# A change to a kernel

A Trainium2 kernel in raw Bass. Each change is traced through the code before it is run; then its result is given, and at the end why.

## The inputs

From the reference program:

~~~python
D_MODEL = 1024
BATCH = 1
SEQ = 1024
DEPTH = 1
DEC_BATCH = 1
DEC_SEQ = 64
PAST_LEN = 512
CHUNK = 64
N_META = 16
HEAD_DIM = 64
R_HEADS = 8
R_WIDTH = R_HEADS * HEAD_DIM
DECAY_LORA = 64
AAA_LORA = 64
GATE_LORA = 128
R_COLS = 3 * R_WIDTH + DECAY_LORA + AAA_LORA + GATE_LORA
LNX_EPS = 64e-5
A_HEADS = 8
A_KV_HEADS = 2
A_GROUP = A_HEADS // A_KV_HEADS
A_WIDTH = A_HEADS * HEAD_DIM
A_KV_WIDTH = A_KV_HEADS * HEAD_DIM
WINDOW = 128
WIN_CHUNKS = WINDOW // CHUNK
SCALE = HEAD_DIM ** -0.5
N_BUCKETS = 32
MAX_DISTANCE = 128
MIX_WIDTH = R_WIDTH + A_WIDTH
IN_COLS = R_COLS + A_WIDTH + 2 * A_KV_WIDTH
D_FF = 4 * D_MODEL
NORM_EPS = 1e-6
NEG = -1e30
kernel_name = 'hymba_rwkv7_swa_sink_stream_step'
~~~

The reference program's inputs, by name, type and shape:

~~~text
x_prompt: float32 [1, 1024, 1024]
x_sample: float32 [1, 64, 1024]
state_wkv: float32 [1, 1, 8, 64, 64]
state_shift: float32 [1, 1, 1, 1792]
cache_win_k: float32 [1, 1, 128, 2, 64]
cache_win_v: float32 [1, 1, 128, 2, 64]
cache_meta_k: float32 [1, 1, 16, 2, 64]
cache_meta_v: float32 [1, 1, 16, 2, 64]
meta_tokens: float32 [16, 1024]
rel_bias: float32 [32, 8]
norm1: float32 [1, 1024]
w_in: float32 [1, 1024, 2560]
mu_shift: float32 [1, 1792]
w0: float32 [1, 512]
w2: float32 [1, 64, 512]
a0: float32 [1, 512]
a2: float32 [1, 64, 512]
g2: float32 [1, 128, 512]
k_k: float32 [1, 512]
k_a: float32 [1, 512]
r_k: float32 [1, 8, 64]
lnx_w: float32 [1, 512]
lnx_b: float32 [1, 512]
q_norm: float32 [1, 64]
k_norm: float32 [1, 64]
attn_sink: float32 [1, 8]
attn_out_norm: float32 [1, 512]
w_out: float32 [1, 1024, 1024]
norm2: float32 [1, 1024]
w_up: float32 [1, 1024, 4096]
w_down: float32 [1, 4096, 1024]
~~~

## The kernel

This version passes the check below. Parts that the changes do not touch are left out, as marked.

~~~python
from contextlib import ExitStack
import numpy as np
import concourse.bass as bass
from concourse import mybir
F32 = mybir.dt.float32
F32R = mybir.dt.float32r
ALU = mybir.AluOpType
ACT = mybir.ActivationFunctionType
AX_X = mybir.AxisListType.X
P = 128
D_MODEL, SEQ, N_META, DEC_SEQ = 1024, 1024, 16, 64
HD = 64
PAD = 48
T = PAD + N_META + SEQ + DEC_SEQ
NT = T // P
S0 = T - DEC_SEQ
KT = D_MODEL // P
RT = 14
QT = 4
NU = 20
K_AT, V_AT = 18, 19
GROUPS = [(PAD, 384 - PAD), (384, 384), (768, 384)]
KEPT = [(64, 320), (384, 384), (768, 384)]
# ... lines 24 to 33 left out
    def __init__(self, sem, per=1):
        self.sem, self.per = sem, per
    def n(self, step, k=0):
        return step * self.per + (k + 1)
def build_program(nc, i, o):
    with ExitStack() as whole:
        used = []
        def sem(name, per=1):
# ... lines 42 to 47 left out
        def sb(name, shape, dt=F32, ctx=whole, side="left"):
            return ctx.enter_context(nc.sbuf_tensor(name, shape, dt, side=side))
        ident = sb("ident", [P, P])
# ... lines 51 to 54 left out
        last_p = sb("last_p", [P, 2, RT])
        w_stage = sb("w_stage", [P, 2, KT, P])
        bank = [whole.enter_context(nc.psum_tensor(f"bank{b}", [P, 512], F32)) for b in range(8)]
        projected = whole.enter_context(ExitStack())
        proj = sb("proj", [P, NU, T], F32, projected)
# ... lines 60 to 80 left out
def phase_project(nc, i, o, s):
    sem, sb, proj, ident, ones_bd, par, eps = (s[k] for k in "sem sb proj ident ones_bd par eps".split())
    w_stage, bank, col, last_p = (s[k] for k in "w_stage bank col last_p".split())
    with ExitStack() as ctx:
# ... lines 85 to 120 left out
        with nc.Block() as block:
# ... lines 122 to 334 left out
            def _(pe):
                def turn(t):
                    pe.wait_ge(x_scaled.sem, x_scaled.n(t))
                    if t >= 2:
                        pe.wait_ge(x_gained.sem, x_gained.n(t - 2, 1))
                    for k in range(KT):
                        mm = pe.transpose(bank[4 + 2 * (t % 2) + k // 4][:, P * (k % 4):P * (k % 4) + P],
                                          x_scl[t % 2][:, P * k:P * k + P], ident[:])
                    mm.then_inc(x_turned.sem, 1)
# ... lines 344 to 390 left out
def phase_heads(nc, i, o, s):
    sem, sb, proj, ident, ones_bd, par, eps = (s[k] for k in "sem sb proj ident ones_bd par eps".split())
    bank, col, w_stage = s["bank"], s["col"], s["w_stage"]
    with ExitStack() as ctx:
# ... lines 395 to 402 left out
        ARs = [AR0, AR1]
# ... lines 404 to 409 left out
        kst, ksm, vmt = buf("kst", [P, 2, 144]), buf("ksm", [P, 80]), buf("vmt", [64, 4, 64])
        Tr, Qm = buf("Tr", [P, 2, 4, 64]), buf("Qm", [P, 4, P])
        Hb, Hs, Lg = buf("Hb", [P, 4, 64]), buf("Hs", [P, 4, 64]), buf("Lg", [P, 4, 145])
        g2, wa, centre = buf("g2s", [P, 512]), s["wa"], buf("centre", [P, P])
        Ha, Hp = buf("Ha", [P, 4, 64]), buf("Hp", [P, 4, 64])
# ... lines 415 to 423 left out
class Setup:
    def __init__(self, i, o, s, v):
        self.i, self.o, self.s, self.v = i, o, s, v
        sem = s["sem"]
        self.masks_in, self.gate_in, self.meta_in, self.sink_in, self.zeroed = (
            sem(n) for n in "masks_in gate_in meta_in sink_in zeroed".split())
        self.st_in, self.ck_in, self.st_t, self.st_c, self.last_c, self.kv_t, self.kv_c, self.outs, self.weighted = (
            sem(n) for n in "states_in ck_in st_t st_c last_c kv_t kv_c kv_outs weighted".split())
        flat = lambda ap: ap.rearrange("p a b -> p (a b)")
        self.kvo = v["ys"][:], v["yq"][:]
        self.last_rows = self.kvo[0][0:2 * RT, 384:512]
        self.states = flat(v["AZ"][0:64])[:, 0:512]
        self.ck = flat(v["X"][0:80])[:, 0:P]
        self.sink8 = v["Qm"][:, 0, 0:8]
    def sync(self, sp):
        i, v = self.i, self.v
        for dst, src, done in ((v["reset"][:], "c_reset", self.masks_in), (v["tri"][:], "c_tri", self.masks_in),
                               (v["lvl"][:], "c_lvl", self.masks_in), (v["id2"][:], "c_id2", self.masks_in),
                               (v["g2"][:], "g2", self.gate_in)):
            sp.dma_start(dst, i[src]).then_inc(done.sem, 16)
# ... lines 444 to 447 left out
        sp.wait_ge(self.kv_c.sem, self.kv_c.n(1))
# ... lines 449 to 452 left out
    def stores(self, sp):
        o = self.o
        for b in range(2):
            sp.wait_ge(self.kv_c.sem, self.kv_c.n(b))
# ... lines 457 to 461 left out
        sp.wait_ge(self.last_c.sem, self.last_c.n(0))
        for b, name in enumerate(("shift_p", "shift_s")):
            sp.dma_start(o[name].rearrange("a b c (r d) -> (a b c r) d", d=P), self.last_rows[RT * b:RT * b + RT, :]).then_inc(self.outs.sem, 16)
    def gpsimd(self, pool):
        pool.memset(self.v["tiny"][:], 1e-35).then_inc(self.zeroed.sem, 1)
        pool.memset(self.v["Ha"][:], 0.0).then_inc(self.zeroed.sem, 1)
# ... lines 468 to 474 left out
    def weights(self, dve):
        ident, ones_bd, col = (self.s[k] for k in "ident ones_bd col".split())
        for p in range(4):
            dve.tensor_scalar(self.v["rk_bd"][:, p], ones_bd[:], col("rk", p), None, ALU.mult)
        dve.scalar_tensor_tensor(out=self.v["centre"][:], in0=ones_bd[:], scalar=-1.0 / HD, in1=ident[:],
# ... lines 480 to 485 left out
    def loads(self, act):
        i, o = self.i, self.o
        act.dma_start(self.states, i["wkv"].rearrange("h i j -> i h j")).then_inc(self.st_in.sem, 16)
        act.dma_start(self.ck[0:16], i["cmk"]).then_inc(self.ck_in.sem, 16)
        act.dma_start(self.ck[16:80], i["ck"][64:128]).then_inc(self.ck_in.sem, 16)
        for name, src in (("wk_s", "ck"), ("wv_s", "cv")):
            act.dma_start(o[name].rearrange("a b t k d -> (a b t) (k d)")[0:64], i[src][64:128]).then_inc(self.outs.sem, 16)
    def scalar(self, act):
        v, bank = self.v, self.s["bank"]
# ... lines 495 to 525 stand in the diff
        self.full = [sem(f"bank_full{b}").sem for b in range(8)]
        self.read = [sem(f"bank_read{b}").sem for b in range(8)]
        self.where = dict(SCHEDULE)
        self.index, count = {}, [1] * 8
        for step in range(-2, NT + 1):
            for name, b in SCHEDULE:
                if name[-2:] == "''":
                    there = step < NT - 2
                elif name == "asq":
                    there = step == NT - 1
                elif name[-1] == "'":
                    there = -1 <= step < NT - 1
                elif name[-1] == "^" or name in SKIPPED:
                    there = 1 <= step < NT + (name[-1] == "^")
                else:
                    there = 0 <= step < NT
# ... lines 542 to 548 left out
    def read_of(self, name):
        return self.read[self.where[name]]
    def before(self, name, step):
        return self.index[name, step]
    def nth(self, name, step):
        return self.index[name, step] + 1
def tile_heads(nc, s, v, setup, outp, i, o):
    sem, proj, ident, ones_bd, eps, bank, col = (s[k] for k in "sem proj ident ones_bd eps bank col".split())
    tri, lvl, reset, id2, wa, g2, bias, rk_bd, centre, tiny = (
        v[k] for k in "tri lvl reset id2 wa g2 bias rk_bd centre tiny".split())
    ARs, Bt, Kt, bh, kh, Z2, L2, enL, SQ, KE, BB, RK, elc = (v[k] for k in "ARs Bt Kt bh kh Z2 L2 enL SQ KE BB RK elc".split())
    AZ, btok, ktok, vtok, Ab, Ak, X, XT, P5, Xs, XTs, Pm, WU = (
        v[k] for k in "AZ btok ktok vtok Ab Ak X XT P5 Xs XTs Pm WU".split())
    Tr, Qm, Ha, Hb, Hs, Hp, ys, yq = (v[k] for k in "Tr Qm Ha Hb Hs Hp ys yq".split())
    kst, vtk, vmt, vms, ksm, Lg, Pr, Pq, PT, PTm, nm, sm = (v[k] for k in "kst vtk vmt vms ksm Lg Pr Pq PT PTm nm sm".split())
# ... lines 564 to 570 left out
    yq_ok, yrs, yg_ok, yb_ok = (sem(n) for n in "yq_ok yrs yg_ok yb_ok".split())
# ... lines 572 to 583 left out
    def attends(j, e):
        return j + e > 0
# ... lines 586 to 599 left out
    v_in = lambda j: proj[:, 8:12, cols(j)]
    against_r = lambda M, j: M[:, 1 + j % 2]
    LAST = NT - 1
    with nc.Block() as block:
        @block.tensor
        def _(pe):
# ... lines 606 to 628 left out
            def turn(j, name, src):
                pe.wait_ge(f.read_of(name), f.before(name, j))
                for p in range(4):
                    mm = pe.transpose(out(name)[:, P * p:P * p + P], src[:, p], ident[:])
                mm.then_inc(full(name), 1)
            def turn_hats(j):
                pe.wait_ge(bh_ok.sem, bh_ok.n(j))
                turn(j, "tr_b", bh[:])
                pe.wait_ge(kh_ok.sem, kh_ok.n(j))
                turn(j, "tr_k", kh[:])
# ... lines 639 to 651 left out
            def level_p(j, l):
                name = f"p{l}"
                pe.wait_ge(x_ok.sem, x_ok.n(j, l - 1))
                pe.wait_ge(f.read_of(name), f.before(name, j))
                for h in range(8):
                    for i in range(4):
                        x = X[square[i], h, within[i]] if l == 1 else Xs[square[i], h]
                        mm = pe.matmul(out(name)[square[i], 32 * h:32 * h + 32], Ab[square[i], 0, h, within[i]], x, start=True, stop=True)
                mm.then_inc(full(name), 1)
            def level_t(j, l):
                name = f"t{l}"
                pe.wait_ge(f.read_of(f"p{l}"), f.nth(f"p{l}", j))
                if l > 1:
                    pe.wait_ge(f.read_of(f"t{l - 1}"), f.nth(f"t{l - 1}", j))
                pe.wait_ge(f.read_of(name), f.before(name, j))
                for h in range(8):
                    for i in range(4):
                        xt = XT[square[i], h, within[i]] if l == 1 else XTs[square[i], h]
                        mm = pe.matmul(out(name)[square[i], 32 * h:32 * h + 32], Pm[square[i], h], xt, start=True, stop=True)
                mm.then_inc(full(name), 1)
            def corner_p(j):
                pe.wait_ge(x_ok.sem, x_ok.n(j, 4))
                pe.wait_ge(f.read_of("p5"), f.before("p5", j))
                for h in range(8):
                    for e in range(2):
                        first, second = square[2 * e], square[2 * e + 1]
# ... lines 678 to 693 left out
            def scores(j, e):
                if not attends(j, e):
                    return
                pe.wait_ge(kst_ok.sem, kst_ok.n(j))
                if j == LAST and e == 1:
                    pe.wait_ge(cache_k.sem, cache_k.n(0))
                for kv in range(2):
                    name = f"s{e}{'ab'[kv]}"
                    pe.wait_ge(f.read_of(name), f.before(name, j))
                for r in range(2):
                    for half in range(2):
                        for kv in range(2):
                            name = f"s{e}{'ab'[kv]}"
                            mm = pe.matmul(out(name)[chunk[half], 144 * r:144 * r + 144], proj[chunk[kv], 14 + 2 * r + half, cols(j, 64, 64 * e)],
                                           kst[chunk[kv], e], start=True, stop=True)
                            if r == 1 and half == 1:
                                mm.then_inc(full(name), 1)
# ... lines 711 to 777 left out
            def transfers(j):
                pe.wait_ge(f.read_of("tr_b"), f.nth("tr_b", j))
                pe.wait_ge(f.read_of("tr_k"), f.nth("tr_k", j))
# ... lines 781 to 802 left out
            def read_state(j, e, H):
                pe.wait_ge(f.read_of(f"q{e}"), f.nth(f"q{e}", j))
                for p in range(4):
                    for hp in range(2):
                        mm = pe.matmul(out(f"y{e}")[chunk[hp], 256 + 64 * p:320 + 64 * p], H[chunk[hp], p], Qm[chunk[hp], p, chunk[e]],
                                       start=False, stop=p == 3, skip_group_check=True)
                mm.then_inc(full(f"y{e}"), 1)
            def out_centre(j, at):
                pe.wait_ge(f.read_of("y1"), f.nth("y1", j))
                pe.wait_ge(f.read_of("y0"), f.nth("y0", j))
                pe.wait_ge(f.read_of("cen^"), f.before("cen^", at))
                pe.matmul(out("cen^")[:], centre[:], ys[:], start=True, stop=True).then_inc(full("cen^"), 1)
            def out_var(j, at):
                pe.wait_ge(yq_ok.sem, yq_ok.n(j))
                pe.wait_ge(f.read_of("var^"), f.before("var^", at))
                pe.matmul(out("var^")[:], ones_bd[:], yq[:], start=True, stop=True).then_inc(full("var^"), 1)
            def out_gate(j, at):
                pe.wait_ge(f.read_of("gate^"), f.before("gate^", at))
                for p in range(4):
                    mm = pe.matmul(out("gate^")[:, P * p:P * p + P], g2[:, P * p:P * p + P], proj[:, 13, cols(j)], start=True, stop=True)
                mm.then_inc(full("gate^"), 1)
# ... lines 824 to 830 left out
            def step(j):
                first, last = j == 0, j == LAST
                level_p(j, 1)
                if not first:
                    out_centre(j - 1, j)
# ... lines 836 to 872 stand in the diff
                    pairs_b(j + 1)
                H1 = Hs if last else Hb
                if not first:
                    pe.wait_ge(f.read_of("st1"), f.nth("st1", j - 1))
                state_step(j, 0, Ha)
                if not last:
                    pairs_k(j + 1)
                read_state(j, 0, Ha)
                if j + 2 <= LAST:
                    prep_z(j + 2)
                if not last:
                    pe.wait_ge(f.read_of("st0"), f.nth("st0", j))
# ... lines 885 to 897 left out
            pe.wait_ge(setup.st_c.sem, setup.st_c.n(0))
# ... lines 899 to 902 left out
            for j in range(NT):
                step(j)
            pe.wait_ge(f.read_of("st0"), f.nth("st0", LAST))
            outp.recurrent(pe, 0)
            out_centre(LAST, NT)
            outp.attention(pe, 0)
            turn_probs(LAST, 1)
            out_var(LAST, NT)
            pe.wait_ge(f.read_of("st1"), f.nth("st1", LAST))
            outp.recurrent(pe, 1)
            out_gate(LAST, NT)
            outp.attention(pe, 1)
            attend(LAST, 1)
            pe.wait_ge(f.read_of("y1"), f.nth("y1", LAST))
            pe.wait_ge(f.read_of("y0"), f.nth("y0", LAST))
            for b, H in ((3, Hp), (7, Ha)):
# ... lines 919 to 924 stand in the diff
            outp.tile(pe, 3)
            pe.wait_ge(f.read_of("gate^"), f.nth("gate^", NT))
            outp.tile(pe, 4)
            outp.squared(pe, 2)
            pe.wait_ge(hp_c.sem, hp_c.n(1))
            outp.tensor(pe)
        @block.sync
        def _(sp):
            setup.sync(sp)
            for name in ("zw''", "za''"):
                sp.wait_ge(f.full_of(name), f.nth(name, LAST - 2))
            outp.fetch(sp, 0)
            sp.wait_ge(kst_ok.sem, kst_ok.n(LAST))
            outp.fetch(sp, 1)
            sp.wait_ge(f.full_of("gate^"), f.nth("gate^", LAST))
# ... lines 940 to 944 left out
            sp.wait_ge(f.full_of("q1"), f.nth("q1", LAST))
# ... lines 946 to 950 left out
        def _(act):
# ... lines 952 to 958 left out
            def sig_exp(j):
                z = Z2[:].rearrange("p a b -> p (a b)")
                act.wait_ge(f.read_of("zw''"), f.nth("zw''", j - 2))
                act.wait_ge(f.read_of("za''"), f.nth("za''", j - 2))
# ... lines 963 to 978 left out
            def norm_log(j):
                act.wait_ge(f.full_of("kk'"), f.nth("kk'", j - 1))
                act.activation(SQ[:], out("kk'")[:], ACT.Ln, bias=tiny[:]).then_inc(read("kk'"), 1)
            def norm_exp(j):
                act.wait_ge(f.read_of("kk'"), f.nth("kk'", j - 1))
                act.activation(SQ[:], SQ[:], ACT.Exp, scale=-0.5).then_inc(kkrn.sem, 1)
            def stage(j):
                if j > 0:
                    act.wait_ge(f.full_of("s1b"), f.nth("s1b", j - 1))
                    act.activation(kst[:, 0, 16:144], proj[:, K_AT, cols(j, P, -64)], ACT.Copy)
                    act.activation(kst[:, 1, 16:144], proj[:, K_AT, cols(j)], ACT.Copy).then_inc(kst_ok.sem, 1)
                else:
                    for e in range(2):
                        act.activation(kst[:, e, 0:16], proj[:, K_AT, PAD:64], ACT.Copy)
                    act.activation(kst[:, 1, 16:144], proj[:, K_AT, cols(0)], ACT.Copy).then_inc(kst_ok.sem, 1)
            def turned(j):
                act.wait_ge(f.full_of("tr_v"), f.nth("tr_v", j))
                if j > 0:
                    act.wait_ge(f.full_of("tg1"), f.nth("tg1", j - 1))
                act.activation(vtok[:], out("tr_v")[:], ACT.Copy).then_inc(read("tr_v"), 1)
                act.wait_ge(f.full_of("tr_a"), f.nth("tr_a", j))
                act.activation(AZ[:, :, 0:64], out("tr_a")[:].rearrange("p (h d) -> p h d", h=8), ACT.Copy).then_inc(read("tr_a"), 1)
            def turned_hats(j):
                act.wait_ge(f.full_of("tr_b"), f.nth("tr_b", j))
                act.activation(btok[:], out("tr_b")[:], ACT.Copy).then_inc(read("tr_b"), 1)
                act.wait_ge(f.full_of("tr_k"), f.nth("tr_k", j))
                act.activation(ktok[:], out("tr_k")[:], ACT.Copy).then_inc(read("tr_k"), 1)
            def values(j):
# ... lines 1007 to 1010 left out
                if j == LAST:
                    act.activation(vtk[:, 0], b[:, 0:P], ACT.Copy)
                    act.activation(vtk[64:128, 1], b[64:128, P:2 * P], ACT.Copy).then_inc(read("vt"), 1)
                    act.dma_start(vtk[0:64, 1], i["cv"][64:128]).then_inc(cache_v.sem, 16)
                else:
                    act.activation(vtk[:].rearrange("p e c -> p (e c)"), b[:, 0:2 * P], ACT.Copy).then_inc(read("vt"), 1)
            def inverses(j, l):
                act.wait_ge(x_ok.sem, x_ok.n(j, l))
                t = out(f"t{l}")[:, 0:256].rearrange("p (h c) -> p h c", c=32)
                if l == 4:
                    act.activation(XT[:, :, 0:32], t, ACT.Copy, scale=lvl[:, 224:225])
                act.activation(XTs[:], t, ACT.Copy).then_inc(read(f"t{l}"), 1)
            def corner(j):
                act.wait_ge(f.full_of("t5"), f.nth("t5", j))
                act.activation(XT[:, :, 32:64], out("t5")[:, 0:256].rearrange("p (h c) -> p h c", c=32), ACT.Copy).then_inc(read("t5"), 1)
            def probs(j, e):
                if not attends(j, e):
                    return
                act.wait_ge(nm_ok.sem, nth_chunk(nm_ok, j, e))
                if 2 * j + e > 1:
                    before = (j, 0) if e else (j - 1, 1)
                    pm, at = pm_of(*before)
                    act.wait_ge(f.full_of(pm), f.nth(pm, at))
                for r in range(4):
                    last = act.activation(Pr[:, r], Lg[:, r], ACT.Exp, bias=nm[:, r:r + 1], accum_out=sm[:, r:r + 1])
                last.then_inc(pe_ok.sem, 1)
            def probs_turned(j, e):
                if not attends(j, e):
                    return
                (pt, pt_at), (pm, pm_at) = pt_of(j, e), pm_of(j, e)
                act.wait_ge(f.full_of(pt), f.nth(pt, pt_at))
                if 2 * j + e > 1:
                    before = (j, 0) if e else (j - 1, 1)
                    name, at = o_of(*before)
                    act.wait_ge(f.full_of(name), f.nth(name, at))
                act.activation(PT[:], out(pt)[:], ACT.Copy).then_inc(read(pt), 1)
                act.wait_ge(f.full_of(pm), f.nth(pm, pm_at))
                act.activation(PTm[:], out(pm)[0:64, 0:P], ACT.Copy).then_inc(read(pm), 1)
            def attended(j, e):
                if not attends(j, e):
# ... lines 1051 to 1053 left out
                act.activation(proj[:, 14:18, cols(j, 64, 64 * e)], h4(out(name)[:, 0:256]), ACT.Copy).then_inc(read(name), 1)
            def squares(j, at):
                act.wait_ge(f.full_of("cen^"), f.nth("cen^", at))
                act.activation(yq[:], out("cen^")[:], ACT.Square).then_inc(yq_ok.sem, 1)
            def rstd(j, at):
                act.wait_ge(f.full_of("var^"), f.nth("var^", at))
                act.activation(yq[:], out("var^")[:], ACT.Ln, bias=eps[:, 1:2], scale=1.0 / HD).then_inc(read("var^"), 1)
                act.wait_ge(f.read_of("var^"), f.nth("var^", at))
# ... lines 1062 to 1069 left out
            def y_out(j):
                if j > 0:
                    act.wait_ge(f.read_of("gate^"), f.nth("gate^", j))
                for e in range(2):
                    act.wait_ge(f.full_of(f"y{e}"), f.nth(f"y{e}", j))
                    act.activation(q4(ys[:])[:, :, chunk[e]], h4(out(f"y{e}")[:, 256:512]), ACT.Copy).then_inc(read(f"y{e}"), 1)
            def step(j):
                first, last = j == 0, j == LAST
                if last:
# ... lines 1079 to 1087 stand in the diff
                if not last:
                    prep_sq(j + 1)
                else:
                    outp.recurrent_upper(act, 0)
                inverses(j, 2)
                if not first:
                    attended(j - 1, 1)
# ... lines 1095 to 1125 stand in the diff
                if not last:
                    stage(j + 1)
                if first:
                    act.wait_ge(setup.outs.sem, 16 * 10)
                y_out(j)
                if j + 2 <= LAST:
# ... lines 1132 to 1139 left out
            norm_log(0)
            norm_exp(0)
# ... lines 1142 to 1146 left out
            for j in range(NT):
                step(j)
            squares(LAST, NT)
            outp.weights_upper(act, 2)
            probs_turned(LAST, 1)
            rstd(LAST, NT)
            outp.weights_upper(act, 3)
            attended(LAST, 1)
            act.wait_ge(hp_t.sem, hp_t.n(0))
            states = [AZ[0:64, 4 * n:4 * n + 4].rearrange("p h c -> p (h c)") for n in range(2)]
            for b, dst in zip((3, 7), states):
                act.activation(dst, bank[b][0:64, :], ACT.Copy).then_inc(hp_c.sem, 1)
            for n, (src, name) in enumerate(zip(states, ("wkv_p", "wkv_s"))):
                act.wait_ge(hp_c.sem, hp_c.n(n))
                act.dma_start(o[name].rearrange("a b h v k -> v (a b h) k"), src.rearrange("v (h k) -> v h k", h=8)).then_inc(s["wkv_out"].sem, 16)
            outp.scalar(act, ((f.read_of("gate^"), f.nth("gate^", NT)), (f.read_of("o1^"), f.nth("o1^", NT))), range(2, outp.NK + 1))
        @block.vector
        def _(dve):
            def read(name):
# ... lines 1166 to 1168 left out
            def prep_kk0(j):
                dve.tensor_tensor(q4(BB[:]), k_in(j), per_pair("kk"), ALU.mult).then_inc(kk0_ok.sem, 1)
            def prep_z(j):
                for n, (name, bias_) in enumerate((("zw''", "w0"), ("za''", "a0"))):
# ... lines 1173 to 1180 left out
            def prep_norm(j):
                dve.wait_ge(kkrn.sem, kkrn.n(j))
                dve.wait_ge(lx_ok.sem, lx_ok.n(j))
                dve.scalar_tensor_tensor(out=Z2[:, 0], in0=SQ[:], scalar=1e12, in1=BB[:], op0=ALU.min, op1=ALU.mult).then_inc(kkn_ok.sem, 1)
# ... lines 1185 to 1195 left out
            def prep_bt(j):
                dve.wait_ge(b_ok.sem, b_ok.n(j))
                dve.wait_ge(enl_ok.sem, enl_ok.n(j))
                if j > 0:
                    dve.wait_ge(f.full_of("ab1'"), f.nth("ab1'", j - 2))
                dve.tensor_tensor(Bt[:].rearrange("p a t -> p (a t)"), BB[:], enL[:], ALU.mult).then_inc(bt_ok.sem, 1)
            def prep_kt(j):
                dve.wait_ge(ke_ok.sem, ke_ok.n(j, 1))
                if j > 0:
                    dve.wait_ge(f.full_of("ak1'"), f.nth("ak1'", j - 2))
# ... lines 1206 to 1210 left out
            def prep_ar_r(j):
                dve.tensor_tensor(ARs[j % 2][:, :, P:2 * P], r_in(j), q4(L2[:, 0]), ALU.mult).then_inc(ar_ok.sem, 1)
            def prep_rk(j):
                if j > 0:
                    dve.wait_ge(f.full_of("bon"), f.nth("bon", j - 1))
                dve.tensor_tensor(q4(RK[:]), r_in(j), q4(KE[:]), ALU.mult).then_inc(rkk_ok.sem, 1)
            def bonus(j):
                dve.wait_ge(f.full_of("bon"), f.nth("bon", j))
                dve.tensor_tensor(k_in(j), q4(out("bon")[:]), v_in(j), ALU.mult).then_inc(read("bon"), 1)
            def masked_b(j):
                dst = Ab[:, 0:2] if j % 2 == 0 else Ab[:, 0:3:2]
# ... lines 1222 to 1227 left out
            def masked_k(j):
                dst = Ak[:, 0:2] if j % 2 == 0 else Ak[:, 0:3:2]
                for hp in range(2):
                    name = f"ak{hp}'"
                    dve.wait_ge(f.full_of(name), f.nth(name, j - 1))
                    dve.tensor_tensor(dst[:, :, hp::2].rearrange("p x h t -> p h x t"), out(name)[:].rearrange("p (h x t) -> p h x t", h=4, x=2),
# ... lines 1234 to 1237 left out
            def products(j, l):
                name = f"p{l}"
                dve.wait_ge(f.full_of(name), f.nth(name, j))
                src = out(name)[:, 0:256].rearrange("p (h c) -> p h c", c=32)
                if l < 5:
                    dve.tensor_tensor(Pm[:], src, lvl[:, 32 + 32 * l:64 + 32 * l].unsqueeze(1).to_broadcast([P, 8, 32]),
                                      ALU.mult).then_inc(read(name), 1)
                else:
                    dve.tensor_copy(P5[:, :, 0:32], src).then_inc(read(name), 1)
            def turned_x(j, l):
                name = f"t{l}"
                dve.wait_ge(f.full_of(name), f.nth(name, j))
                dve.transpose(Xs[:].rearrange("p h c -> p (h c)"), out(name)[:, 0:256]).then_inc(x_ok.sem, 1)
            def logits(j, e):
                if not attends(j, e):
                    return
                var = min(2 * j + e, 3) - 1
                if 2 * j + e > 1:
                    dve.wait_ge(pe_ok.sem, nth_chunk(pe_ok, j, e) - 1)
                for h in range(2):
                    name = f"s{e}{'ab'[h]}"
# ... lines 1259 to 1264 stand in the diff
            def normalise(j, e):
                if not attends(j, e):
                    return
                dve.wait_ge(pe_ok.sem, nth_chunk(pe_ok, j, e))
                dve.reciprocal(sm[:], sm[:]).then_inc(rec_ok.sem, 1)
# ... lines 1270 to 1272 left out
            def standard(j, at):
                dve.wait_ge(f.full_of("cen^"), f.nth("cen^", at))
                dve.wait_ge(yrs.sem, yrs.n(j))
                dve.tensor_tensor(ys[:], out("cen^")[:], yq[:], ALU.mult).then_inc(read("cen^"), 1)
            def finish(j, at):
                dve.wait_ge(f.full_of("gate^"), f.nth("gate^", at))
                dve.wait_ge(yb_ok.sem, yb_ok.n(j))
                dve.tensor_tensor(r_in(j), q4(ys[:]), q4(out("gate^")[:]), ALU.mult).then_inc(read("gate^"), 1)
            def inner(j):
                for e in range(2):
                    dve.wait_ge(f.full_of(f"q{e}"), f.nth(f"q{e}", j))
                    if j > 0:
                        dve.wait_ge(f.full_of("y1"), f.nth("y1", j - 1))
                    dve.tensor_tensor(Qm[:, :, chunk[e]], h4(out(f"q{e}")[:, 0:256]), ARs[j % 2][:, :, P + 64 * e:P + 64 * e + 64],
# ... lines 1287 to 1293 left out
            def states(j, e, H):
                dve.wait_ge(f.full_of(f"st{e}"), f.nth(f"st{e}", j))
                dve.tensor_copy(H[:].rearrange("p a v -> p (a v)"), out(f"st{e}")[:, 256:512]).then_inc(read(f"st{e}"), 1)
            def step(j):
                first, last = j == 0, j == LAST
# ... lines 1299 to 1338 stand in the diff
                    prep_ar(j + 1)
                inner(j)
                if not last:
                    prep_ar_r(j + 1)
                else:
                    outp.weights_lower(dve, 1)
                transfers(j)
                if not first:
# ... lines 1347 to 1349 left out
                states(j, 0, Hp if last else Hb)
# ... lines 1351 to 1353 left out
                if j + 2 <= LAST:
                    prep_z(j + 2)
                states(j, 1, Ha)
# ... lines 1357 to 1364 left out
            prep_norm(0)
# ... lines 1366 to 1388 left out
        def _(pool):
# ... lines 1390 to 1392 left out
            def prep_hat(j):
# ... lines 1394 to 1397 left out
                if j > 0:
                    pool.wait_ge(f.full_of("tr_k"), f.nth("tr_k", j - 1))
# ... lines 1400 to 1424 left out
            def step(j):
                first, last = j == 0, j == LAST
# ... lines 1427 to 1448 left out
class OutProjection:
    def __init__(self, i, s):
        sem, sb, proj = (s[k] for k in "sem sb proj".split())
# ... lines 1452 to 1454 left out
        with ExitStack() as ctx:
            first = sb("w_first", [P, 3, 2, KT, P], F32R, ctx)
# ... lines 1457 to 1477 left out
    def four(self, u, g):
        c, n = KEPT[g]
        return self.s["proj"][:, u:u + 4, c:c + n]
# ... lines 1481 to 1484 left out
    def upper_four(self, h, g):
        c, n = KEPT[g]
        return self.s["parts"][1][:, 4 * h:4 * h + 4, c:c + n]
    def lower_four(self, h, g):
        c, n = KEPT[g]
        return self.s["parts"][3 * h][:, :, c:c + n]
    def a_squares(self, g):
        c, n = KEPT[g]
        return self.hT[:, 0:4, c:c + n] if g else self.scratch[:, 0:4]
    def a_rstd(self, g):
# ... lines 1495 to 1501 stand in the diff
        return self.s["bank"][5 if k % 2 == 0 else 3]
    def stage(self, m):
        proj, w_stage = self.s["proj"], self.s["w_stage"]
        return proj[:, (12, 18)[m], 0:D_MODEL].rearrange("p (k c) -> p k c", k=KT) if m < 2 else w_stage[:, m % 2]
    def staged(self, m):
        return (self.w_first[m].sem, 48) if m < 2 else (self.w_in[m % 2].sem, 48 * (m // 2))
    def fetch(self, sp, m):
        w, c, dst = self.i["w_out"], slice(P * m, P * m + P), self.stage(m)
        for rows, k, src in ((slice(0, P), slice(0, 4), w[0:512, c].rearrange("(k p) c -> p k c", p=P)),
                             (slice(0, 64), slice(4, 8), w[512:768, c].rearrange("(k p) c -> p k c", p=64)),
                             (slice(64, P), slice(4, 8), w[768:1024, c].rearrange("(k p) c -> p k c", p=64))):
            sp.dma_start(dst[rows, k, :], src).then_inc(self.staged(m)[0], 16)
    def load_x(self, sp, t):
        sp.dma_start(self.xs[t % 3], self.i["x"][P * t:P * t + P, :]).then_inc(self.xs_in[t % 3].sem, 16)
    def sync(self, sp):
# ... lines 1517 to 1523 left out
        for t in range(3, NT):
# ... lines 1525 to 1541 left out
    def attention_upper(self, act, g):
        act.wait_ge(self.a_scaled.sem, self.a_scaled.n(g))
        act.activation(self.upper_four(1, g), self.a_rows(g), ACT.Copy).then_inc(self.a_hi_ok.sem, 1)
# ... lines 1545 to 1592 left out
    def scaled(self, dve, g):
        dve.wait_ge(self.a_rs_ok.sem, self.a_rs_ok.n(g))
        for t in range(4):
            a = self.a_rows(g)[:, t]
            last = dve.scalar_tensor_tensor(out=a, in0=a, scalar=self.s["col"]("an", t), in1=self.a_rstd(g), op0=ALU.mult, op1=ALU.mult)
        last.then_inc(self.a_scaled.sem, 1)
    def attention_lower(self, dve, g):
        dve.wait_ge(self.a_hi_ok.sem, self.a_hi_ok.n(g))
        dve.tensor_tensor(self.lower_four(1, g), self.a_rows(g), self.upper_four(1, g).bitcast(F32), ALU.subtract).then_inc(self.a_lo_ok.sem, 1)
# ... lines 1602 to 1658 left out
    def attention(self, pe, k):
        g, m = k // KT, k % KT
        c, n = KEPT[g]
        out, ident = self.out_bank(k), self.s["ident"]
# ... lines 1663 to 1675 left out
    def turned(self, pe, k):
        g, m = k // KT, k % KT
        c, out, ident = KEPT[g][0], self.x_bank(k), self.s["ident"]
        if k < TURNED + 2:
            pe.wait_ge(self.read.sem, self.read.n(k - 2))
        else:
            pe.wait_ge(self.x_copied.sem, self.x_copied.n(k - 2 - TURNED))
        for t in range(3 * g, 3 * g + 3):
            if m == 0:
                pe.wait_ge(self.xs_in[t % 3].sem, 16 * (t // 3 + 1))
            x = self.xs[t % 3][:, P * m:P * m + P]
            if t == 0:
                mm = pe.matmul(out[:, 0:P - c], x, ident[:, c:P], start=True, stop=True)
            else:
                mm = pe.transpose(out[:, P * t - c:P * t + P - c], x, ident[:])
        mm.then_inc(self.x_turned.sem, 1)
# ... lines 1692 to 1702 left out
def norm_square(act, s, v, k):
    g, m = k // KT, k % KT
    c, n = KEPT[g]
    if m == 0:
        if g == 2:
            act.wait_ge(v["ln_ok"].sem, v["ln_ok"].n(0))
        dst = v["acc"][:, g % 2, 0:n]
    else:
# ... lines 1711 to 1714 left out
        dst = v["sq"][:, m % 2, 0:n]
# ... lines 1716 to 1732 left out
    pe.matmul(s["bank"][6 + g % 2][:, 0:n], s["ones"][:], v["acc"][:, g % 2, 0:n], start=True, stop=True).then_inc(v["sum_ok"].sem, 1)
# ... lines 1734 to 1739 left out
    act.activation(rs, s["bank"][6 + g % 2][:, 0:n], ACT.Ln, bias=s["eps"][:, 0:1], scale=1.0 / D_MODEL).then_inc(v["ln_ok"].sem, 1)
# ... lines 1741 to 1762 left out
def mlp(nc, i, o, s, v):
    sem, sb, ident, w_stage, bank, up_in = (s[k] for k in "sem sb ident w_stage bank up_in".split())
    proj, hT = s["proj"], v["hT"]
    NB = FT // 2
    dn_in = [sem(f"down_loaded{b}", 16) for b in range(2)]
    outp = s["outp"]
# ... lines 1769 to 1773 left out
    with ExitStack() as ctx:
# ... lines 1775 to 1793 left out
        LAST = ((range(0, 11), 0), (range(11, 12), 1), (range(12, 13), 2), (range(13, 19), 3),
# ... lines 1795 to 1801 left out
        with nc.Block() as block:
# ... lines 1803 to 1936 left out
            def _(pe):
# ... lines 1938 to 1974 left out
                def turn(t):
                    pe.wait_ge(dn_add.sem, dn_add.n(NB - 1, KT * (t // 3) + KT - 1))
                    if t >= 2:
                        pe.wait_ge(y_act.sem, y_act.n(t - 2))
                        pe.wait_ge(y_dve.sem, y_dve.n(t - 2))
                    lo = 64 if t == 0 else 0
                    for m in range(KT):
                        mm = pe.transpose(bank[y_bank(t) + m // 4][0:P - lo, P * (m % 4):P * (m % 4) + P],
                                          hT[:, m, P * t + lo:P * t + P], ident[:])
                    mm.then_inc(y_full.sem, 1)
# ... lines 1985 to 2059 left out
~~~

## The check

Each version is built for the chip and then run in the instruction-level simulator with its race detector on. The run must end, and the outputs must be finite and agree with the reference within bounds. A version can fail by a data race, a semaphore race, a deadlock, NaN or inf, wrong values, a read of memory that it has not written, or a refusal by the build. The simulator fills memory that was never written with NaN and refuses most reads of bytes that still belong to an earlier tile.

## Change 1, to the kernel above

~~~diff
--- before.py
+++ after.py
@@ -495,31 +495,30 @@
         act.wait_ge(self.kv_t.sem, self.kv_t.n(1))
         for b in range(2):
             dst = self.kvo[b]
-            act.activation(dst[:, 0:P], bank[1 + b][:, 0:P], ACT.Copy)
-            act.activation(dst[0:64, P:2 * P], bank[1 + b][0:64, P:2 * P], ACT.Copy)
-            act.activation(dst[0:16, 2 * P:3 * P], bank[1 + b][0:16, 2 * P:3 * P], ACT.Copy).then_inc(self.kv_c.sem, 1)
-        act.activation(self.last_rows, bank[0][0:2 * RT, 0:P], ACT.Copy).then_inc(self.last_c.sem, 1)
+            act.activation(dst[:, 0:P], bank[2 + b][:, 0:P], ACT.Copy)
+            act.activation(dst[0:64, P:2 * P], bank[2 + b][0:64, P:2 * P], ACT.Copy)
+            act.activation(dst[0:16, 2 * P:3 * P], bank[2 + b][0:16, 2 * P:3 * P], ACT.Copy).then_inc(self.kv_c.sem, 1)
+        act.activation(self.last_rows, bank[2][0:2 * RT, 384:512], ACT.Copy).then_inc(self.last_c.sem, 1)
         act.wait_ge(self.st_t.sem, self.st_t.n(0))
-        act.activation(v["Hs"][:].rearrange("p a b -> p (a b)"), bank[3][:, 0:256], ACT.Copy)
-        act.activation(v["ksm"][:], bank[3][:, 256:336], ACT.Copy).then_inc(self.st_c.sem, 1)
+        act.activation(v["Hs"][:].rearrange("p a b -> p (a b)"), bank[0][:, 0:256], ACT.Copy)
+        act.activation(v["ksm"][:], bank[0][:, 256:336], ACT.Copy).then_inc(self.st_c.sem, 1)
     def tensor(self, pe):
         bank, proj, ident, last_p = (self.s[k] for k in "bank proj ident last_p".split())
-        pe.transpose(bank[0][0:2 * RT, 0:P], last_p[:].rearrange("p a b -> p (a b)"), ident[:])
+        pe.transpose(bank[2][0:2 * RT, 384:512], last_p[:].rearrange("p a b -> p (a b)"), ident[:])
         for b, u in enumerate((K_AT, V_AT)):
-            pe.transpose(bank[1 + b][:, 0:P], proj[:, u, S0 - P:S0], ident[:])
-            pe.transpose(bank[1 + b][0:64, P:2 * P], proj[:, u, S0:T], ident[:])
-            pe.transpose(bank[1 + b][0:16, 2 * P:3 * P], proj[:, u, PAD:64], ident[:]).then_inc(self.kv_t.sem, 1)
+            pe.transpose(bank[2 + b][:, 0:P], proj[:, u, S0 - P:S0], ident[:])
+            pe.transpose(bank[2 + b][0:64, P:2 * P], proj[:, u, S0:T], ident[:])
+            pe.transpose(bank[2 + b][0:16, 2 * P:3 * P], proj[:, u, PAD:64], ident[:]).then_inc(self.kv_t.sem, 1)
         pe.wait_ge(self.st_in.sem, 16)
         pe.wait_ge(self.ck_in.sem, 32)
         for p in range(4):
-            pe.transpose(bank[3][:, 64 * p:64 * p + 64], self.states[:, P * p:P * p + P], ident[0:64, 0:64])
-        pe.transpose(bank[3][:, 256:336], self.ck, ident[0:80, 0:80]).then_inc(self.st_t.sem, 1)
-SCHEDULE = [("p1", 0), ("cen^", 5), ("t1", 2), ("pt1^", 6), ("pm1^", 4), ("vt", 7), ("p2", 1), ("o1^", 4), ("t2", 3),
-            ("kk'", 6), ("asq", 6), ("p3", 0), ("s0a", 4), ("s0b", 7), ("t3", 2), ("var^", 6),
-            ("p4", 1), ("tr_v", 4), ("tr_a", 7), ("t4", 3), ("bon", 6), ("p5", 0), ("z", 4), ("t5", 1),
-            ("gate^", 5), ("s1a", 7), ("s1b", 6), ("tr_b", 0), ("tr_k", 2),
-            ("wu0", 1), ("wu1", 3), ("pt0", 4), ("pm0", 7), ("q0", 1), ("q1", 3), ("tg0", 0), ("tg1", 2), ("o0", 6),
-            ("ab0'", 4), ("ab1'", 7), ("st0", 0), ("ak0'", 6), ("ak1'", 5), ("y0", 1), ("zw''", 4), ("za''", 7), ("st1", 2), ("y1", 3)]
+            pe.transpose(bank[0][:, 64 * p:64 * p + 64], self.states[:, P * p:P * p + P], ident[0:64, 0:64])
+        pe.transpose(bank[0][:, 256:336], self.ck, ident[0:80, 0:80]).then_inc(self.st_t.sem, 1)
+SCHEDULE = [("p1", 5), ("cen^", 3), ("t1", 6), ("pt1^", 1), ("pm1^", 4), ("p2", 5), ("s0a", 2), ("s0b", 7), ("vt", 0),
+            ("t2", 6), ("o1^", 4), ("p3", 5), ("kk'", 1), ("asq", 1), ("t3", 6), ("tr_v", 2), ("tr_a", 7), ("p4", 5),
+            ("var^", 1), ("t4", 6), ("bon", 4), ("p5", 5), ("z", 2), ("t5", 6), ("tr_b", 7), ("tr_k", 1), ("s1a", 0), ("s1b", 5),
+            ("wu0", 2), ("wu1", 6), ("pt0", 4), ("pm0", 7), ("q0", 1), ("q1", 3), ("gate^", 5), ("tg0", 0), ("tg1", 2), ("o0", 6),
+            ("ab0'", 7), ("ab1'", 4), ("st0", 0), ("ak0'", 6), ("ak1'", 5), ("y0", 1), ("zw''", 7), ("za''", 4), ("st1", 2), ("y1", 3)]
 SKIPPED = "s0a s0b pt0 pm0 o0".split()
 class Fills:
     def __init__(self, sem):
@@ -836,37 +835,37 @@
                 level_t(j, 1)
                 if not first:
                     turn_probs(j - 1, 1)
+                level_p(j, 2)
+                scores(j, 0)
                 values(j)
-                level_p(j, 2)
+                level_t(j, 2)
                 if not first:
                     attend(j - 1, 1)
-                level_t(j, 2)
+                level_p(j, 3)
                 if not last:
                     prep_kk(j + 1)
                 else:
                     pe.wait_ge(f.read_of("asq"), f.before("asq", j))
                     outp.squared(pe, 0)
                     pe.sem_inc(full("asq"), 1)
-                level_p(j, 3)
-                scores(j, 0)
                 level_t(j, 3)
+                turn(j, "tr_v", v_in(j))
+                turn(j, "tr_a", ARs[j % 2][:, :, 0:P])
+                level_p(j, 4)
                 if not first:
                     out_var(j - 1, j)
-                level_p(j, 4)
-                turn(j, "tr_v", v_in(j))
-                turn(j, "tr_a", ARs[j % 2][:, :, 0:P])
                 level_t(j, 4)
                 bonus(j)
                 corner_p(j)
                 solve(j)
                 corner_t(j)
-                if not first:
-                    out_gate(j - 1, j)
+                turn_hats(j)
                 scores(j, 1)
-                turn_hats(j)
                 apply(j)
                 turn_probs(j, 0)
                 read_inner(j)
+                if not first:
+                    out_gate(j - 1, j)
                 transfers(j)
                 attend(j, 0)
                 if not last:
@@ -919,6 +918,7 @@
                 for p in range(4):
                     mm = pe.transpose(bank[b][0:64, P * p:P * p + P], H[:, p], ident[:])
             mm.then_inc(hp_t.sem, 1)
+            pe.wait_ge(f.read_of("var^"), f.nth("var^", NT))
             outp.tile(pe, 2)
             outp.squared(pe, 1)
             pe.wait_ge(f.read_of("o1^"), f.nth("o1^", NT))
@@ -1079,9 +1079,8 @@
                     outp.squares(act, 0)
                 if not first:
                     squares(j - 1, j)
+                    probs_turned(j - 1, 1)
                 inverses(j, 1)
-                if not first:
-                    probs_turned(j - 1, 1)
                 if last:
                     act.wait_ge(kst_ok.sem, kst_ok.n(j))
                     act.activation(kst[:, 1, 0:80], ksm[:], ACT.Copy).then_inc(cache_k.sem, 1)
@@ -1095,31 +1094,28 @@
                 values(j)
                 if not last:
                     sig_out(j + 1)
+                    norm_log(j + 1)
+                    norm_exp(j + 1)
                 else:
                     outp.weights_upper(act, 0)
-                inverses(j, 3)
-                if not last:
-                    norm_log(j + 1)
-                else:
                     act.wait_ge(rkk_ok.sem, rkk_ok.n(j))
                     outp.rstd(act, 0, f.read_of("asq"))
+                probs(j, 0)
+                inverses(j, 3)
+                turned(j)
                 if not first:
                     rstd(j - 1, j)
-                probs(j, 0)
-                turned(j)
+                if last:
+                    outp.attention_upper(act, 0)
                 inverses(j, 4)
-                if not last:
-                    norm_exp(j + 1)
-                else:
-                    outp.attention_upper(act, 0)
                 solved(j)
                 corner(j)
                 if not last:
                     prep_exp(j + 1)
                 else:
                     outp.weights_upper(act, 1)
+                turned_hats(j)
                 applied(j)
-                turned_hats(j)
                 probs_turned(j, 0)
                 probs(j, 1)
                 attended(j, 0)
@@ -1259,6 +1255,9 @@
                     dve.wait_ge(f.full_of(name), f.nth(name, j))
                     dve.scalar_tensor_tensor(out=Lg[:, 2 * h:2 * h + 2, 0:144], in0=out(name)[:, 0:288].rearrange("p (a c) -> p a c", a=2),
                                              scalar=SCALE, in1=bias[:, var, 2 * h:2 * h + 2], op0=ALU.mult, op1=ALU.add).then_inc(read(name), 1)
+            def highest(j, e):
+                if not attends(j, e):
+                    return
                 dve.wait_ge(f.read_of(f"s{e}b"), f.nth(f"s{e}b", j))
                 dve.wait_ge(f.read_of(f"s{e}a"), f.nth(f"s{e}a", j))
                 dve.tensor_reduce(nm[:], Lg[:], AX_X, ALU.max, negate=True).then_inc(nm_ok.sem, 1)
@@ -1299,40 +1298,43 @@
                 products(j, 1)
                 if not first:
                     normalise(j - 1, 1)
-                    prep_rk(j)
                 turned_x(j, 1)
                 if not last:
                     prep_kk0(j + 1)
                 else:
                     outp.recurrent_lower(dve, 0)
                 products(j, 2)
+                logits(j, 0)
                 turned_x(j, 2)
+                highest(j, 0)
                 products(j, 3)
+                if not first:
+                    prep_rk(j)
+                turned_x(j, 3)
                 if not last:
                     prep_scan(j + 1)
                 else:
                     outp.weights_lower(dve, 0)
-                turned_x(j, 3)
+                products(j, 4)
                 if not last:
                     prep_ke0(j + 1)
                 else:
                     outp.scaled(dve, 0)
-                logits(j, 0)
-                products(j, 4)
                 turned_x(j, 4)
+                if not last:
+                    prep_norm(j + 1)
                 products(j, 5)
                 if not first:
                     standard(j - 1, j)
-                if not last:
-                    prep_norm(j + 1)
-                else:
-                    outp.attention_lower(dve, 0)
                 bonus(j)
                 if not last:
                     prep_bb(j + 1)
                     prep_ke(j + 1)
+                else:
+                    outp.attention_lower(dve, 0)
                 normalise(j, 0)
                 logits(j, 1)
+                highest(j, 1)
                 if not last:
                     prep_bt(j + 1)
                     prep_kt(j + 1)
@@ -1495,7 +1497,7 @@
         c, n = KEPT[g]
         return self.hT[:, 4, c:c + n] if g else self.scratch[:, 4]
     def sum_bank(self, g):
-        return self.s["bank"][6 if g == 0 else 7][:, 0:KEPT[g][1]]
+        return self.s["bank"][1 if g == 0 else 7][:, 0:KEPT[g][1]]
     def out_bank(self, k):
         return self.s["bank"][(0, 2, 1, 4, 5, 3)[k] if k < TURNED else (0, 2, 1, 4)[(k - TURNED) % 4]]
     def x_bank(self, k):
~~~

### Trace

1. The diff, in order.
- Setup: the kv transposes move from banks 1,2 to 2,3, last_p from bank 0 to bank 2 columns 384:512, and the state transposes from bank 3 to bank 0.
- `SCHEDULE`: new banks and a new order, including cen^ 5→3, p/t 0..3→5/6, var^ 6→1, and kk'/asq 6→1. gate^ stays in 5 but comes later.
- PE `step`: scores(j,0), values, out_var, turn_hats and out_gate are reordered.
- PE tail: a wait on read var^(NT) is added before `outp.tile(pe, 2)`.
- ACT `step`: probs_turned, norm_log/norm_exp, probs, turned, rstd and turned_hats are reordered.
- DVE: `logits` is split into `logits` and `highest`; prep_rk, prep_scan, prep_norm and attention_lower move.
- `sum_bank(0)`: 6→1.

2. Setup. PE writes last_p to bank 2, then kv to banks 2 and 3 at columns 0:384. 384:512 is disjoint from that. ACT waits `kv_t.n(1)` before any read, and matmuls complete in program order per the Trainium skill's TensorE page, so the last_p transpose is done by then. The state transposes then use bank 0 while ACT reads 2 and 3, so there is no bank conflict. PE holds `pe.wait_ge(setup.st_c.sem, ...)` before the step loop, and st_c is ACT's last copy. Closed.

3. Does PE's issue order match `SCHEDULE` bank by bank? The indices are per-bank counts. For a middle step, PE issues:
- p1(5), cen^(3), t1(6), pt1^(1), pm1^(4), p2(5), s0a(2), s0b(7), vt(0), t2(6), o1^(4), p3(5), kk'(1), t3(6);
- tr_v(2), tr_a(7), p4(5), var^(1), t4(6), bon(4), p5(5), z(2), t5(6), tr_b(7), tr_k(1), s1a(0), s1b(5);
- wu0(2), wu1(6), pt0(4), pm0(7), q0(1), q1(3), gate^(5), tg0(0), tg1(2), o0(6), ab0'(7), ab1'(4), st0(0), ak0'(6), ak1'(5), y0(1), zw''(7), za''(4), st1(2), y1(3).
That is the list's order. Within the step, each bank's next fill waits on the previous one's read.

4. Can the new pairings form a cycle? p1 in bank 5 waits on the read of ak1', done by DVE `masked_k`. It is not among the printed lines of DVE's step from `products(j, 1)` to `inner(j)`, and the step opens with that products call, so it is issued at the end of step j-1 or in the prologue, ahead of products(j,1). gate^ in 5 waits on s1b, read by logits(j,1), which precedes inner(j). ak1' waits on the read of gate^, done by `finish`, whose place is in left-out lines. zw'' still follows ab0' and za'' follows ab1', because both pairs swapped together.

5. DVE `logits(j,0)` now precedes turned_x(j,2). Does it wait on something PE issues after t2? It needs s0a and s0b, both issued before t2. t2 needs read p2, which products(j,2) gives before logits, and read t1 from ACT's inverses(j,1). No cycle. `highest` rewrites nm after logits waited for the previous probs through pe_ok, so nm and Lg are safe.

6. prep_rk(j) moves after products(j,3), still before prep_ke0(j+1), and bon is issued much later. In the last step ACT waits rkk_ok before probs and inverses(3). DVE reaches prep_rk after products(j,3), which needs p3; p3 needs x_ok(j,2) and read p2, neither of which depends on that ACT wait. Closed.

7. prep_norm(j+1) waits lx_ok and now precedes products(j,5) and standard. If the producer of lx_ok stands behind either of those on its own queue, this stalls. The lines that increment lx_ok and the Pool order are left out, so nothing is concluded.

8. turned_hats rewrites btok and ktok earlier. It waits full tr_b(j), and PE completion order puts step j-1's matmuls before that. Closed. sum_bank(0)=1 agrees with asq in bank 1, behind `f.before("asq", j)`.

9. The PE tail, with fixed banks. At step NT the fills are cen^(3), pt1^(1), pm1^(4), o1^(4), var^(1), gate^(5). PE issues recurrent 0, out_centre, attention 0, turn_probs, out_var, wait st1, recurrent 1, out_gate, attention 1, attend. Then come waits on read y1 and y0 at LAST, and `for b, H in ((3, Hp), (7, Ha))` transposes into `bank[3]` and `bank[7]`. Does anything hold bank 3 until cen^(NT) has been read? The fill is `pe.matmul(out("cen^")[:], centre[:], ys[:], ...)`, all 512 columns of bank 3. It has two readers: ACT `squares(LAST, NT)` and DVE `standard(LAST, NT)`, and only the second does `.then_inc(read("cen^"), 1)`.

10. Old arrangement: cen^ and gate^ shared bank 5. out_gate(LAST, NT) waits `f.before("gate^", NT)`, which was then the read of cen^(NT), and bank 3 last held y1, which the explicit wait covers. New arrangement: bank 5's previous fill before gate^(NT) is gate^(LAST), so out_gate no longer implies standard. The wait on read y1(LAST) is one count lower than read cen^(NT) on bank 3's semaphore, and out_centre already met it.

11. Could another wait imply standard? attend(LAST, 1) fills o1^ in bank 4 behind read pm1^, which ACT gives in probs_turned(LAST, 1). That comes after squares(LAST, NT), so ACT's read is ordered, but before rstd(LAST, NT). standard waits `yrs.n(j)`, the result of that rstd chain, so it comes later still. The added wait on read var^(NT) stands after the transposes, guards bank 1, and is given by rstd's first activation rather than by standard. The later o1^ and gate^ waits also stand after the transposes. The inner waits of recurrent(1), attention(1) and attend are left out; they work on output group 0 and on attention chunks, and no printed line ties them to the final standard.

12. Bank 7's transpose: bank 7's last fill is pm0(LAST), with no ab0' or zw'' in the last step. ACT's probs_turned(LAST, 0) copies it, well before probs_turned(LAST, 1), which PE's o1^ fill waits for. Only bank 3 is exposed.

13. Consequence: PE's transposes of Hp write partitions 0:64 of bank 3 while DVE's `dve.tensor_tensor(ys[:], out("cen^")[:], yq[:], ALU.mult)` may be pending or running. The Trainium skill's PSUM page says two engines on the same bank and quadrant at once collide, and that an overwritten region is not guarded. Normalised outputs of the last tile could also be wrong, but the unordered pair comes first.

14. Weighing. The schedule order, setup banks and logits split hold. The lx_ok question cannot be decided from the printed lines. The lost order between standard(LAST, NT) and the bank 3 transposes follows from printed waits and ranks first. The forecast is a data race on PSUM bank 3 in the tail.

Verdict before the run: it fails with a data race (chance of passing: 9 in 100).

### Result

The version failed with a data race.

~~~text
PsumBankConflict: PSUM bank conflict (core 0): PE WRITE(bank3) and the earlier DVE READ(bank3) both use PSUM bank 3, partitions 0-31, and nothing orders them: the earlier instruction is DVE instruction #575 and engine PE is only synchronized with DVE instructions through #573.
Prior Instruction I-10455 : DVE TensorTensor wait:S[yrs]>=9 out=[dt.float32@ys_set:[[512, 128], [1, 512]]] in=[dt.float32@bank3_set:[[512, 128], [1, 512]], dt.float32@yq_set:[[512, 128], [1, 512]]] op=AluOpType.mult  update:S[bank_read3]++1
Current Instruction I-7714 :  PE Matmult wait:S[bank_read1]>=54 out=[dt.float32@bank3_set:[[512, 64], [1, 128]]] in=[dt.float32@ident_set:[[128, 128], [1, 128]], dt.float32@Hp_set:[[256, 128], [1, 64]]] start_tensor_calc=True stop_tensor_calc=True is_transpose=True tile_size=(128, 64) tile_position=(0, 0) 
~~~

## Trying a fix

Steps 9 to 11 found this: PE I-7714, the `Hp` transpose into bank 3, waits only for `bank_read1>=54`, the read of y0(LAST); DVE #575 (`yrs>=9`) is `standard(LAST, NT)`, reading cen^(NT). Only `bank_read3` counting that read orders them; step 12 clears bank 7.

~~~diff
--- before.py
+++ after.py
@@ -915,4 +915,5 @@
             pe.wait_ge(f.read_of("y1"), f.nth("y1", LAST))
             pe.wait_ge(f.read_of("y0"), f.nth("y0", LAST))
+            pe.wait_ge(f.read_of("cen^"), f.nth("cen^", NT))
             for b, H in ((3, Hp), (7, Ha)):
                 for p in range(4):
~~~

The wait asks `bank_read3` for 28, one more than y1(LAST) gives, and only `standard(LAST, NT)` supplies it. No cycle should follow: the old `out_gate(LAST, NT)` needed this read even earlier, and cen^ and var^ are issued before the new wait. The remaining risk is a later fault in the output projection, whose bank waits are largely left out. The printed tail guards banks 1, 4 and 5, so a pass is likely. Chance of passing: 84 in 100.

The patched version passed the check.

The run confirms that one more `bank_read3` count ends the conflict; nothing was run on a chip. The patch cures the fault and gives up overlap between `standard(LAST, NT)` and both transpose groups. Doing bank 7 first, with the wait between the groups, would hold back less, untested. The cause's "waits only for" names the wait that the instruction carries; PE had also passed the y1(LAST) wait, `bank_read3` at 27. The cause's "Only `bank_read3`" is too strong: the later gate^(NT) read, given by `finish`, which reads `ys`, would likely order them too. The forecast's 28 is right.

## Why change 1 failed

The deciding rule, from the message and the Trainium skill's PSUM page: two engines in one bank and quadrant must be ordered. Before the change cen^ and gate^ shared a bank, so `f.before("gate^", NT)` carried the wait for cen^'s read ahead of the transposes. The page says hardware raises an error and colliding reads return wrong data, so a run on a chip could end in an error with wrong data if the accesses overlap.

The trace in hindsight. The forecast was right. Steps 9 to 11 decided it and hold: bank 3's new owner, the lost wait through gate^, and the y1 wait one count short. The message does not show the y1 count, which follows from `SCHEDULE`. Step 3's later part, with pairs, states and the z fills, and the claim that each fill waits, rested partly on left-out lines. So did step 4's place for `masked_k`, and step 11's chain from rstd to `yrs` and attend's inner waits. The message confirms that none of those left-out waits covered `standard`. Step 7's lx_ok doubt is settled only for the simulator: the patched version leaves the DVE order as it was and does not stall. The trace named no second fault, and the run of the patched version showed none.

To carry over. When a bank schedule is changed, list each hand-written use of a fixed bank outside it, find the last scheduled fill of that bank under the new map, and check that some wait, on that fill's read or on something that follows from it, orders every other engine's read of the fill before the use. A wait that came free because two names shared a bank can go when they part.
